# A change to a kernel

A Trainium2 kernel in Tile. Each change is traced through the code before it is run; then its result is given, and at the end why.

## The inputs

From the reference program:

~~~python
D_MODEL = 1024
BATCH = 1
SEQ = 512
DEPTH = 2
N_MIXERS = 2
D_FF = ((8 * D_MODEL // 3 + 127) // 128) * 128
HALF_STEP = 0.5
RMS_EPS = 1e-6
MASK_VALUE = -1e30
NSA_HEAD_DIM = 64
NSA_HEADS = D_MODEL // NSA_HEAD_DIM
NSA_KV_HEADS = NSA_HEADS // 4
NSA_GROUP = NSA_HEADS // NSA_KV_HEADS
CMP_BLOCK = 32
CMP_STRIDE = 16
CMP_HIDDEN = NSA_HEAD_DIM
SEL_BLOCK = 64
N_SELECT = 16
WINDOW = 512
Q_BLOCK = 32
FORCED_SCORE = 1e4
NSA_IN = NSA_HEADS * NSA_HEAD_DIM + 6 * NSA_KV_HEADS * NSA_HEAD_DIM + 3 * NSA_HEADS
RWKV_HEAD_DIM = 64
RWKV_HEADS = D_MODEL // RWKV_HEAD_DIM
DECAY_LORA = max(32, int(round(1.8 * D_MODEL ** 0.5 / 32)) * 32)
AAA_LORA = max(32, int(round(1.8 * D_MODEL ** 0.5 / 32)) * 32)
GATE_LORA = max(32, int(round(0.6 * D_MODEL ** 0.8 / 32)) * 32)
GN_EPS = 64e-5
RWKV_IN = 3 * D_MODEL + DECAY_LORA + AAA_LORA + GATE_LORA
kernel_name = 'hybrid_nsa_rwkv7_macaron_sandwich'
_first_inputs = setup_inputs
_narrow_inputs = setup_inputs
~~~

The reference program's inputs, by name, type and shape:

~~~text
x: float32 [1, 512, 1024]
ffn1_norm_pre: float32 [2, 1024]
ffn1_w_gu: float32 [2, 1024, 5632]
ffn1_w_down: float32 [2, 2816, 1024]
ffn1_norm_post: float32 [2, 1024]
mix_norm_pre: float32 [2, 1024]
nsa_w_in: float32 [1, 1024, 2608]
nsa_pe_k: float32 [1, 32, 64]
nsa_w_ck1: float32 [1, 32, 64, 64]
nsa_w_ck2: float32 [1, 64, 64]
nsa_pe_v: float32 [1, 32, 64]
nsa_w_cv1: float32 [1, 32, 64, 64]
nsa_w_cv2: float32 [1, 64, 64]
nsa_w_out: float32 [1, 1024, 1024]
rwkv_mu: float32 [1, 6, 1024]
rwkv_w_in: float32 [1, 1024, 3360]
rwkv_w0: float32 [1, 1024]
rwkv_w_w2: float32 [1, 64, 1024]
rwkv_a0: float32 [1, 1024]
rwkv_w_a2: float32 [1, 64, 1024]
rwkv_w_g2: float32 [1, 160, 1024]
rwkv_k_k: float32 [1, 1024]
rwkv_k_a: float32 [1, 1024]
rwkv_r_k: float32 [1, 16, 64]
rwkv_gn_w: float32 [1, 1024]
rwkv_gn_b: float32 [1, 1024]
rwkv_w_out: float32 [1, 1024, 1024]
mix_norm_post: float32 [2, 1024]
ffn2_norm_pre: float32 [2, 1024]
ffn2_w_gu: float32 [2, 1024, 5632]
ffn2_w_down: float32 [2, 2816, 1024]
ffn2_norm_post: float32 [2, 1024]
~~~

## The kernel

This version passes the check below. Parts that the changes do not touch are left out, as marked.

~~~python
import math
from itertools import chain
from contextlib import ExitStack
import numpy as np
import concourse.bass as bass
import concourse.tile as tile
from concourse import mybir
from concourse.masks import make_identity
F32 = mybir.dt.float32
F32R = mybir.dt.float32r
AF = mybir.ActivationFunctionType
OP = mybir.AluOpType
AX = mybir.AxisListType
PSUM = bass.MemoryType.PSUM
P = 128
S = 512
D = 1024
KT = D // P
FF = 2816
FT = FF // P
NB = S // P
CH = 1024
TAIL = 3
NRAW = 3
NW = 4
# ... lines 26 to 29 left out
C = 64
GN_EPS = 64e-5
# ... lines 32 to 40 left out
NSP = 9
NSQ = 5
NPT = 6
def weave(first, *others, every=1):
    for i, _ in enumerate(first):
        for g in others:
            if i % every == 0:
                next(g, None)
class Fill:
    def __init__(self, *gs):
        self.all = (i for g in gs for i in g)
# ... lines 52 to 56 left out
class Net:
    def __init__(self, ctx, tc, io):
        self.tc, self.nc, self.io = tc, tc.nc, io
        nc = self.nc
        self.const = ctx.enter_context(tc.tile_pool(name="const", bufs=1))
        self.act = ctx.enter_context(tc.tile_pool(name="act", bufs=1))
        self.ps = ctx.enter_context(tc.tile_pool(name="ps", bufs=4, space=PSUM))
        dram = ctx.enter_context(tc.tile_pool(name="park", bufs=1, space=bass.MemoryType.DRAM))
        self.hpark = dram.tile([S, D], F32, name="hpark")
        self.dram = dram
        self.ident = self.const.tile([P, P], F32, name="ident")
        self.mhalf = self.const.tile([P, 16], F32, name="mhalf")
        nc.vector.memset(self.mhalf, -0.5)
        self.wpool = ctx.enter_context(tc.tile_pool(name="wpool", bufs=1))
        self.chunk = 0
        self.stack = []
        self.turn = {}
        self.kinds = KINDS
        self.pins = {}
        self.first = []
    def cst(self, name):
        c0, n, rows = CONST[name]
# ... lines 79 to 83 left out
    def pop(self, n=1):
        for _ in range(n):
            self.stack.pop().__exit__(None, None, None)
# ... lines 87 to 104 left out
        self.slots = self.push("slots")
    def bank(self, kind="bank"):
        k = self.kinds[kind]
        i = self.turn.get(kind, 0)
        self.turn[kind] = i + 1
        tag = f"p{k[i % len(k)]}"
        return self.ps.tile([P, 512], F32, tag=tag, name=tag, bufs=1)
    def slot(self, dtype=F32, shape=(P, S)):
        return self.slots.tile(list(shape), dtype, tag="slot", name="slot", bufs=self.nslots)
    def small(self, shape, name, bufs=4, dtype=F32):
        return self.work.tile(list(shape), dtype, tag=name, name=name, bufs=bufs)
# ... lines 116 to 133 stand in the diff
            (eng or nc.vector).tensor_sub(lo, raw, hi.bitcast(F32))
        return raw, hi, lo
    def ahead(self, c0):
        c, self.chunk = self.chunk, c0
        for _ in range(4):
            raw = self.raw_weights()
            hi, lo = [[self.slot(F32R) for _ in range(2)] for _ in range(2)]
            for i in range(2):
                self.split(raw[:, S * i:S * i + S], hi[i], lo[i])
            self.first.append((raw, hi, lo))
        self.chunk = c
    def gain(self, name, i, tag):
        g = self.hpool.tile([P, D], F32, tag=tag, name=tag)
        self.nc.sync.dma_start(out=g, in_=self.io[name][i:i + 1, :].to_broadcast([P, D]))
# ... lines 148 to 155 stand in the diff
    def xn(self):
        return self.work.tile([P, D], F32, name="xn", bufs=4)
    def early_pair(self):
        t = self.xn().bitcast(F32R)
        return t[:, 0:S], t[:, S:2 * S]
    def junk(self):
        return self.small([P, 512], "junk", 1)
    def rstd(self, src, half=1.0):
        nc = self.nc
        ss = self.small([P, 2], "ss")
        for q in range(2):
            nc.scalar.activation(self.junk(), src[q], AF.Square, scale=1.0 / (half * math.sqrt(D)),
                                 accum_out=ss[:, q:q + 1])
        r = self.small([P, 2], "rstd")
        nc.vector.tensor_scalar(r[:, 0:1], ss[:, 0:1], ss[:, 1:2], 1e-6 / half ** 2, op0=OP.add, op1=OP.add)
        nc.gpsimd.tensor_tensor(r[:, 1:2], r[:, 0:1], self.mhalf[:, 0:1], op=OP.pow)
        return r[:, 1:2]
    def prenorm(self, b, g, alone=False):
        nc = self.nc
        lo, hi = [slice(q * 512, q * 512 + 512) for q in range(2)]
# ... lines 176 to 184 left out
    def by_feat(self, x, q, kind):
        t = self.bank(kind)
        for j in range(4):
            kt = q * 4 + j
            self.nc.tensor.transpose(t[:, j * P:(j + 1) * P], x[:, kt * P:(kt + 1) * P], self.ident)
        return t.rearrange("p (k c) -> p k c", k=4)
    def to_feat(self, b, x, xh, xl, kind=None):
        for q in range(2):
            tv = self.by_feat(x, q, kind or ("bank", "bank", "sc", "pt")[b])
            ks, tb = slice(q * 4, q * 4 + 4), slice(b * P, b * P + P)
# ... lines 195 to 205 left out
    def to_x(self, name, i, g=None):
        xh = self.act.tile([P, KT, S], F32R, name="xh")
        xl = self.act.tile([P, KT, S], F32R, name="xl")
        g = g or self.gain(name, i, "gpre")
        def after(b, alone=False):
            self.to_feat(b, self.prenorm(b, g, alone), xh, xl)
        return xh, xl, after
    def feat_tile(self, out, xh, xl, w=None, ts=slice(0, S)):
        raw, hi, lo = w or self.weights()
        part = lambda t, k: t[k // 4][:, P * (k % 4):P * (k % 4) + P] if isinstance(t, list) else t[:, P * k:P * k + P]
        for kt in range(KT):
# ... lines 217 to 223 left out
        pb = [self.bank() for _ in range(4)]
        for th in range(2):
# ... lines 226 to 228 left out
    def tok_proj(self, n, src, gpost, half, after, ahead=False):
# ... lines 230 to 292 left out
        sa, sb = self.xn(), self.xn()
        s1, s2, s3, s4 = sa[:, 512:1024], sa[:, 0:512], sb[:, 0:512], sb[:, 512:1024]
        ws = []
        def pair(src, n):
            hi = self.wpool.tile([P, CH], F32R, name="whi", bufs=NW)
# ... lines 298 to 308 left out
        def prod(bank, w, h, x, more=False):
# ... lines 310 to 312 left out
        A, B, E = [self.bank(k) for k in ("sa", "sb", "se")]
        p, q = [self.small([P, S], "sp", NSQ) for _ in range(2)]
        p1, p2, q1, q2 = p[:, 0:H], p[:, H:S], q[:, 0:H], q[:, H:S]
# ... lines 316 to 331 left out
    def ffn(self, xh, xl, gpost, after, ahead=False):
# ... lines 333 to 357 left out
    def nsa(self, xh, xl):
        nc, io = self.nc, self.io
# ... lines 360 to 391 left out
            cw[t] = [self.wpool.tile([P, CH], F32, tag="raw", name="raw", bufs=NRAW).rearrange("p (i c) -> p i c", i=16),
                     loc.tile([P, 16], F32, name=f"cpe{t}"), loc.tile([64, P], F32, name=f"cw2{t}")]
# ... lines 394 to 521 left out
        def turned(g):
            tp = self.bank()
            for b in range(NB):
                nc.tensor.transpose(tp[:, b * P:b * P + P], scs[g][:, b].rearrange("p u n -> p (u n)"), self.ident)
            pcts[g] = scs[g].rearrange("p b u n -> p (b u n)")
            nc.scalar.activation(pcts[g], tp, AF.Copy)
            yield
        def biases(g):
            for u in range(4):
                t = loc.tile([P, S], F32, name="bias", bufs=NBIAS)
# ... lines 532 to 581 left out
        def combine(g):
# ... lines 583 to 594 left out
            for j in range(2):
# ... lines 596 to 602 left out
                for br, dst in ((0, y), (1, o[:, 1, j])):
                    bc = self.bank("sc")
# ... lines 605 to 609 left out
        def steps(*gs):
            for g in gs:
                yield from g
# ... lines 613 to 620 left out
        self.kinds = NSA_KINDS
        bias, sums, ps, os = {}, {}, {}, {}
        fill = Fill(vproj(), gproj(), compressed(0), qproj(2), turned(0), qproj(3), compressed(1), kproj(1, 0), turned(1),
# ... lines 624 to 627 left out
        for r, (g, b, _, brs) in enumerate(rounds):
            ahead, m = iter(()), 0
            if r + 1 < len(rounds):
                f, c, items, _ = rounds[r + 1]
# ... lines 632 to 650 left out
        self.kinds = KINDS
        self.pop(2)
        return opair
    def to_u(self, name, i):
        u = self.act.tile([P, KT, S], F32, tag="xh", name="xh")
        g = self.gain(name, i, "gpre")
        def after(b):
            x = self.prenorm(b, g)
            for q in range(2):
                tv = self.by_feat(x, q, "bank" if b < 2 else ("sc", "pt")[b - 2])
                o = u[:, q * 4:q * 4 + 4, b * P:(b + 1) * P]
                if q or b < 2:
                    self.nc.scalar.activation(o, tv, AF.Copy)
                else:
                    self.nc.vector.tensor_copy(o, tv)
        return u, after
    def rwkv(self, u, layer):
        nc, io = self.nc, self.io
        KAPPA = math.exp(-0.5)
# ... lines 670 to 676 stand in the diff
        vp = self.push("rwkv")
        big = lambda: vp.tile([P, D], F32, tag="big", name="big", bufs=8)
        two = lambda: vp.tile([P, D], F32, tag="two", name="two", bufs=2)
        ab = lambda: vp.tile([P, 4 * D], F32, tag="ab", name="ab", bufs=4)
        tmp = lambda: vp.tile([P, S], F32, name="tmp", bufs=4)
        halves = lambda t: [t.bitcast(F32R)[:, S * i:S * i + S] for i in range(2)]
        self.xn = big
        self.junk = lambda: vp.tile([P, 512], F32, tag="tb", name="junk", bufs=2)
        prm = vp.tile([P, 19 * KT], F32, name="prm")
        nc.sync.dma_start(out=prm[:, 0:12 * KT], in_=io["rwkv_prm"])
        mu = lambda i, kt: prm[:, i * KT + kt:i * KT + kt + 1]
        omu = lambda i, kt: mu(13 + i, kt)
        par = lambda i, j: prm[:, (6 + i) * KT + j:(6 + i) * KT + j + 1]
        W0, A0, KK, KA, RK, GB, OKA = range(7)
        for d, s, n in ((6 + OKA, 6 + KA, 1), (13, 0, 6)):
            nc.vector.tensor_scalar(prm[:, d * KT:(d + n) * KT], prm[:, s * KT:(s + n) * KT], -1.0, 1.0,
# ... lines 693 to 701 stand in the diff
        nc.sync.dma_start(out=ind.rearrange("p k h -> p (k h)"), in_=self.cst("ind"))
        sel = vp.tile([64, CH], F32R, name="sel")
        st = big()
        nc.sync.dma_start(out=st[0:64], in_=self.cst("sel"))
        nc.gpsimd.tensor_copy(sel, st[0:64])
        keep = big()[:, 0:S]
        nc.vector.memset(keep, 1.0)
        nc.vector.memset(keep[:, 0:S:C], 0.0)
        vpark = self.dram.tile([S, D], F32, name="vpark")
        gpark = self.dram.tile([P + 32, S], F32, name="gpark")
# ... lines 712 to 714 left out
        pc = vp.tile([P, KT, NC], F32, name="pc")
        bonx = vp.tile([P, NC, KT, 2], F32, name="bonx")
        v3 = lambda t: t.rearrange("p (c t) -> p c t", t=C)
        turn = [0]
        def either():
            turn[0] += 1
            return nc.vector if turn[0] % 3 else nc.gpsimd
        def mix(i, kt, eng):
            t = big()
            h, l = halves(t)
            x = vp.tile([P, S], F32, tag="tb", name="tb", bufs=2)
            nc.scalar.activation(x, u[:, kt, :], AF.Copy, scale=omu(i, kt))
            nc.vector.scalar_tensor_tensor(x[:, 1:], u[:, kt, 0:S - 1], mu(i, kt), x[:, 1:], op0=OP.mult, op1=OP.add)
            nc.scalar.activation(h, x, AF.Copy)
            eng.tensor_sub(l, x, h.bitcast(F32))
            return h, l
        AB = [[ab().rearrange("p (j c t) -> p j c t", j=4, c=NC) for _ in range(2)] for _ in range(2)]
        sides = lambda j: [t[:, j % 4] for t in AB[j // 4]]
        def decay():
            self.chunk = base
            view = lambda t: t.rearrange("p (k c) -> p k c", k=KT)
            w = view(self.raw_weights())
            wm = [view(self.wpool.tile([P, CH], F32R, name="whi", bufs=NW).bitcast(F32)) for _ in range(2)]
            for r in range(2):
                for i, t in zip((16 + r, 3 + r), wm):
                    m = prm[:, i * KT:(i + 1) * KT].rearrange("p (k o) -> p k o", o=1).to_broadcast([P, KT, 64])
                    nc.vector.tensor_tensor(t[:, :, own[r]], w[:, :, own[r]], m, op=OP.mult)
            pb = self.bank()
            for th in range(2):
                t0 = HS * th
                for kt in range(KT):
                    nc.tensor.matmul(pb[:, t0:t0 + HS], wm[0][:, kt, :], u[:, kt, t0:t0 + HS],
                                     start=kt + th == 0, stop=False, skip_group_check=True)
                t1 = max(t0, 1)
                for kt in range(KT):
                    nc.tensor.matmul(pb[:, t1:t0 + HS], wm[1][:, kt, :], u[:, kt, t1 - 1:t0 + HS - 1],
                                     start=False, stop=th == 1 and kt == KT - 1, skip_group_check=True)
                yield
            xs = halves(big())
            t = tmp()
            nc.scalar.activation(t[0:64], pb[0:64], AF.Tanh)
            for r, src in enumerate((t[0:64], pb[64:128])):
                nc.scalar.activation(xs[r][own[r]], src, AF.Copy)
                nc.vector.tensor_sub(xs[r][own[1 - r]], src, xs[r][own[r]].bitcast(F32))
            self.chunk = base + 3
            w2 = [self.weights() for _ in range(2)]
            for j in range(KT):
                js = slice(j * P, j * P + P)
# ... lines 763 to 781 stand in the diff
            for n, r0, pb in zip((P, 32), (0, P), pbs):
# ... lines 783 to 793 stand in the diff
                em = v3(tmp())
                nc.scalar.activation(em, cum, AF.Exp, scale=kap[:, 0:1])
                nc.scalar.activation(A[:, :, C:], cum, AF.Exp, scale=kap[:, 1:2])
                nc.gpsimd.tensor_mul(A[:, :, 0:C], aa, em)
                nc.vector.tensor_scalar(aa, aa, par(KA, j), par(OKA, j), op0=OP.mult, op1=OP.add)
# ... lines 799 to 811 stand in the diff
                            xs[kt] = mix(i, kt, eng())
                        for n in range(4):
                            ns, ws = slice(P * n, P * n + P), slice(512 * kk + P * n, 512 * kk + P * n + P)
                            if i == 2:
# ... lines 816 to 862 stand in the diff
                    c = HC * th + q % HC
                    for e in range(2):
                        nc.tensor.matmul(gb[own[e], q, :], B[own[e], c, 0:C], A[own[e], c, 0:C], start=True, stop=True)
                gs = vp.tile([P, 2 * HC, C], F32, tag="tb", name="tb", bufs=2)
                nc.vector.tensor_tensor(gs, gb, mask, op=OP.mult)
                nc.sync.dma_start(out=md[th][8 * jp:8 * jp + 8].rearrange("q e s t -> (e s) q t"), in_=gs)
# ... lines 869 to 890 stand in the diff
                    t = vp.tile([P, 256], F32, name="tmpi")[:, 0:n * m].rearrange("p (i k) -> p i k", i=n)
                    nc.gpsimd.tensor_tensor(t, ms[:, j, j + 1:32].rearrange("p (i o) -> p i o", o=1).to_broadcast([P, n, m]),
# ... lines 893 to 911 stand in the diff
                    for i in range(16):
                        for e in range(2):
                            r1, r2 = slice(64 * e, 64 * e + 32), slice(64 * e + 32, 64 * e + 64)
                            q = 16 * h + i
                            if w == 0:
                                nc.tensor.matmul(zv[r2, i, :], mt[r1, i, 32:64], t11[r1, q, :], start=True, stop=True)
                            else:
                                nc.tensor.matmul(zv[r1, i, :], z[r2, q, :], mt[r2, i, 32:64], start=True, stop=True)
                    for e in range(2):
                        r1, r2 = slice(64 * e, 64 * e + 32), slice(64 * e + 32, 64 * e + 64)
                        if w == 0:
# ... lines 923 to 929 stand in the diff
        def bonus():
            bon = self.bank("bon")
            for j in range(KT):
                A, B = sides(j)
                pr = tmp()
                nc.vector.scalar_tensor_tensor(v3(pr), A[:, :, C:], par(RK, j), B[:, :, C:], op0=OP.mult, op1=OP.mult)
                for b in range(NB):
                    nc.tensor.matmul(bon[:, 16 * b + 2 * j:16 * b + 2 * j + 2], pr[:, b * P:b * P + P],
                                     ind[:, j, 2 * j:2 * j + 2], start=True, stop=True)
                yield
            for b in range(NB):
                for r in range(2):
                    nc.vector.tensor_copy(bonx[hi, 2 * b + r].rearrange("p k e -> p (k e)"),
                                          bon[64 * r:64 * r + 64, 16 * b:16 * b + 16])
            yield
        def value(g, b, acc):
            t = tmp()
            if b % 2:
                nc.vector.tensor_copy(t, acc)
# ... lines 949 to 1058 stand in the diff
            raw, wh, wl = self.weights()
            gh, gl = halves(big())
            t = tmp()
            nc.sync.dma_start(out=t, in_=gpark[0:P])
            self.split(t, gh, gl)
            raw = self.raw_weights()
            wr, gr, t = self.wpool.tile([P, CH], F32R, name="whi", bufs=NW), halves(big())[0], tmp()
            for i in range(3):
                nc.sync.dma_start(out=t[32 * i:32 * i + 32], in_=gpark[P:P + 32])
            for x, y, q in ((wr, raw, 2), (gr, t, 1)):
                qs = slice(32 * q, 32 * q + 32)
                nc.scalar.activation(x[0:96], y[0:96], AF.Copy)
                nc.vector.tensor_sub(x[qs], y[qs], x[qs].bitcast(F32))
            terms = ((wh, gh), (wh, gl), (wl, gh), (wr[0:96], gr[0:96]))
            for jp in range(4):
                if jp % 2 == 0:
                    prs = ab().bitcast(F32R).rearrange("p (i w t) -> p i w t", i=4, w=2)
                ys = [tmp() for _ in range(2)]
# ... lines 1077 to 1083 stand in the diff
                        nc.scalar.activation(v3(ys[e][:, HS * th:HS * th + HS]), tv[:, :, e, :], AF.Identity,
                                             bias=par(GB, 2 * jp + e))
                for e in range(2):
                    i = 2 * jp + e
                    gp = self.bank("fin")
                    for n, (w, x) in enumerate(terms):
                        nc.tensor.matmul(gp, w[:, i * P:i * P + P], x, start=n == 0, stop=n == 3)
                    nc.vector.tensor_mul(ys[e], ys[e], gp)
                    pairs[i] = [prs[:, i % 4, w, :] for w in range(2)]
                    self.split(ys[e], *pairs[i])
                yield
# ... lines 1095 to 1112 stand in the diff
            nc.sync.dma_start(out=g, in_=io[nm][layer:layer + 1, :].to_broadcast([P, D]))
            gains.append(g)
        hh = ab().rearrange("p (b d) -> p b d", b=NB)
        self.h = [hh[:, b] for b in range(NB)]
        for b in range(NB):
            nc.sync.dma_start(out=self.h[b], in_=self.hpark[b * P:b * P + P, :])
        fin = finish()
        off = base + 31
        acc = [self.bank("g") for _ in range(4)]
        for kp in range(KT // 2):
            next(fin, None)
            self.chunk = off + kp
            w = self.weights()
            for kk in range(2):
                kt = 2 * kp + kk
                for b in range(NB):
                    self.mm3(acc[b], [t[:, b * P:b * P + P] for t in pairs[kt]],
                             [t[:, 512 * kk:512 * kk + 512] for t in w[1:]], kt == 0, kt == KT - 1)
        weave(fin)
        self.chunk = off + 4
        ws = [self.weights() for _ in range(4)]
        xh, xl = [self.act.tile([P, KT, S], F32R, tag=t, name=t) for t in ("xh", "xl")]
        self.turn["fin"] = 0
        for b in range(NB):
            other = self.bank("fin")
            for kt in range(KT):
# ... lines 1139 to 1144 left out
        self.kinds = KINDS
# ... lines 1146 to 1156 left out
def pack_nsa(w_in):
    q = pack_cols(w_in, 0, 8)
    kc, vc, ks, _, kw, _ = [pack_cols(w_in, 1024 + 256 * i, 2) for i in range(6)]
# ... lines 1160 to 1169 left out
def _consts():
# ... lines 1171 to 1186 left out
    ind = (h == 2 * p + (i // 64)[:, :, None]).astype(f)
    parts["ind"] = ind.reshape(P, KT * 32)
    sel = np.zeros((P, KT, P), f)
# ... lines 1190 to 1199 left out
CONST = {}
# ... lines 1201 to 1209 left out
    w2 = np.stack([np.concatenate([w, w]) for w in (w_w2, w_a2)])
# ... lines 1211 to 1222 left out
        xh, xl, after = net.to_x("ffn1_norm_pre", 0, g)
# ... lines 1224 to 1302 left out
    io = {k: nc.dram_tensor(f"in_{k}", v.shape, mybir.dt.from_np(v.dtype), kind="ExternalInput").ap()
          for k, v in arrays.items()}
# ... lines 1305 to 1309 left out
~~~

## The check

Each version is built for the chip and then run in the instruction-level simulator with its race detector on. The run must end, and the outputs must be finite and agree with the reference within bounds. A version can fail by a data race, a semaphore race, a deadlock, NaN or inf, wrong values, a read of memory that it has not written, or a refusal by the build. The simulator fills memory that was never written with NaN and refuses most reads of bytes that still belong to an earlier tile. Tile gives a tile its slot at its first write; tiles of one tag take their slots in the order in which the code first writes them, while other ready work may be reordered; a deadlock over slots is found when the kernel is built. The race detector takes semaphore waits and drains, with what follows from them, as order. Queue order serves between TensorE's matmuls and transposes, except in the row-tile case below; on another engine it does not order a compute instruction's write after an earlier compute instruction's read, whatever the distance. It also counts as data races, when nothing orders them, two engines on one PSUM bank and 32-partition quadrant, reads included; two matmuls from different row tiles of one tiling mode into one bank and quadrant; and two Pool instructions in which different Q7 cores both read or both write the same 16 partitions, the cores being counted from each operand's start partition. A wait on an engine's compute instruction covers its earlier compute instructions. Most reads of SBUF or PSUM bytes last written under another tensor's name are refused, padding included.

## Change 1, to the kernel above

~~~diff
--- before.py
+++ after.py
@@ -116,18 +116,19 @@
     def raw_weights(self, raw=None):
         if raw is None:
             raw = self.wpool.tile([P, CH], F32, name="raw", bufs=NRAW)
-        self.nc.sync.dma_start(out=raw, in_=self.io["wpack"][self.chunk])
+        self.last_raw = self.nc.sync.dma_start(out=raw, in_=self.io["wpack"][self.chunk])
         self.chunk += 1
         return raw
-    def weights(self, eng=None, pins=()):
+    def weights(self, eng=None, pins=(), raw=None):
         nc = self.nc
-        raw = self.raw_weights()
+        if raw is None:
+            raw = self.raw_weights()
         hi = self.wpool.tile([P, CH], F32R, name="whi", bufs=NW)
         lo = self.wpool.tile([P, CH], F32R, name="wlo", bufs=NW)
         with ExitStack() as ctx:
             for a, _ in pins:
                 ctx.enter_context(self.tc.issue_after(a.ins))
-            nc.scalar.activation(hi, raw, AF.Copy)
+            self.last_hi = nc.scalar.activation(hi, raw, AF.Copy)
         with ExitStack() as ctx:
             for _, b in pins:
                 ctx.enter_context(self.tc.issue_after(b.ins))
@@ -148,8 +149,9 @@
         return g
     def mm3(self, out, lhs, rhs, start, stop, more=False):
         for i, (a, b) in enumerate(((0, 0), (0, 1), (1, 0))):
-            self.nc.tensor.matmul(out, lhs[a], rhs[b], start=start and i == 0, stop=stop and i == 2,
-                                  skip_group_check=more)
+            m = self.nc.tensor.matmul(out, lhs[a], rhs[b], start=start and i == 0, stop=stop and i == 2,
+                                      skip_group_check=more)
+        return m
     def split(self, src, hi, lo, eng=None):
         i = self.nc.scalar.activation(hi, src, AF.Copy)
         return i, (eng or self.nc.vector).tensor_sub(lo, src, hi.bitcast(F32))
@@ -670,7 +672,7 @@
         NC, HC, HS = S // C, S // C // 2, S // 2
         base = self.chunk
         self.kinds = {"bank": (0, 1, 2, 3, 4, 5), "low": (3, 4, 5, 6), "ot": (6, 7), "bon": (7,), "iv": (6, 7),
-                      "g": (0, 1, 2, 3), "yb": (4, 5), "sb": (6, 7), "fin": (4, 5, 6, 7)}
+                      "g": (0, 1), "tr": (2, 3), "y": (4, 5), "d": (6, 7), "fin": (4, 5, 6, 7)}
         self.kinds.update({f"f{b}": (b, 4 + b) for b in range(NB)})
         self.turn = {}
         self.open_work()
@@ -693,9 +695,6 @@
                                     op0=OP.mult, op1=OP.add)
         own = [slice(0, 64), slice(64, 128)]
         lo, hi = own
-        gnw = vp.tile([P, 512], F32, name="gnw")
-        for e in range(2):
-            nc.sync.dma_start(out=gnw[own[e], :], in_=io["rwkv_gnw"][e:e + 1, :].to_broadcast([64, 512]))
         tri = vp.tile([P, 2 * C], F32, name="tri")
         nc.sync.dma_start(out=tri, in_=self.cst("tri"))
         ind = vp.tile([P, KT, 32], F32, name="ind")
@@ -763,19 +762,20 @@
                 pw, pa = [self.bank("low") for _ in range(2)]
                 for r, out in enumerate((pw, pa)):
                     nc.tensor.matmul(out, w2[r][1][:, js], xs[r], start=True, stop=False)
-                    nc.tensor.matmul(out, w2[r][2][own[r], js], xs[r][own[r]], start=False, stop=True)
+                    nc.tensor.matmul(out, w2[r][2][:, js], xs[r], start=False, stop=True)
                 B = sides(j)[1]
                 nc.scalar.activation(cums[j], pw, AF.Sigmoid, bias=par(W0, j))
                 nc.scalar.activation(B[:, :, C:], v3(pa), AF.Sigmoid, bias=par(A0, j))
                 nc.vector.tensor_tensor_scan(cums[j], keep, cums[j], 0.0, OP.mult, OP.add)
                 yield
+        gx, gs = [], []
         def gate():
             self.chunk = base + 1
             part = lambda t, kt, n: t[:, kt * P:kt * P + n]
             ws = [self.weights() for _ in range(2)]
             pbs = [self.bank() for _ in range(2)]
             for kt in range(KT):
-                x = mix(5, kt, nc.gpsimd)
+                x = gx[kt]
                 for n, w, pb in zip((P, 32), ws, pbs):
                     self.mm3(pb[0:n], [part(t, kt, n) for t in w[1:]], x, kt == 0, kt == KT - 1)
                 yield
@@ -783,11 +783,15 @@
                 t = tmp()
                 nc.scalar.activation(t[0:n], pb[0:n], AF.Sigmoid)
                 nc.sync.dma_start(out=gpark[r0:r0 + n], in_=t[0:n])
+                gs.append(t[0:n, S - 1:S])
         def decays():
             kap = self.small([P, 2], "kap", 1)
             last = sides(KT - 1)[1][:, NC - 1, 2 * C - 1:]
             for i, k in enumerate((KAPPA, -KAPPA)):
                 nc.vector.tensor_scalar(kap[:, i:i + 1], last, 0.0, k, op0=OP.mult, op1=OP.add)
+                for g in gs:
+                    n = g.shape[0]
+                    nc.vector.scalar_tensor_tensor(kap[0:n, i:i + 1], g, 0.0, kap[0:n, i:i + 1], op0=OP.mult, op1=OP.add)
             for j in range(KT):
                 A, B = sides(j)
                 cum, aa = v3(cums[j]), B[:, :, C:]
@@ -799,13 +803,19 @@
                 nc.gpsimd.tensor_mul(aa, aa, em)
                 nc.gpsimd.tensor_copy(pc[:, j, :], A[:, :, 2 * C - 1])
                 yield
-        def dense(i, off, evict, eng, other=iter(())):
+        anchor, raws = {}, {}
+        def load(n):
+            if n not in raws:
+                self.chunk = base + n
+                raws[n] = self.raw_weights()
+            return raws.pop(n)
+        def dense(i, off, evict, eng, other=iter(()), done=None):
             xs = {}
             for g in range(2):
                 acc = [self.bank() for _ in range(4)]
                 for kp in range(KT // 2):
-                    self.chunk = base + off + 4 * g + kp
-                    w = self.weights()
+                    w = self.weights(raw=load(off + 4 * g + kp))
+                    anchor["act"], anchor["sp"] = self.last_hi, self.last_raw
                     for kk in range(2):
                         kt = 2 * kp + kk
                         if g == 0:
@@ -816,47 +826,49 @@
                                 lhs, rhs = [t[:, ns] for t in xs[kt]], [t[:, 512 * kk:512 * kk + 512] for t in w[1:]]
                             else:
                                 lhs, rhs = [t[:, ws] for t in w[1:]], xs[kt]
-                            self.mm3(acc[n], lhs, rhs, kt == 0, kt == KT - 1)
+                            anchor["pe"] = self.mm3(acc[n], lhs, rhs, kt == 0, kt == KT - 1)
                         next(other, None)
                         yield
                 for n in range(4):
                     evict(g, n, acc[n])
                     yield
-        n2 = []
+                if done:
+                    yield from done(g)
+        n2 = {}
         def key(g, n, acc):
             j = 4 * g + n
             A, B = sides(j)
-            if j == 0:
-                n2.append(self.bank("bon"))
+            if n == 0:
+                n2[g] = self.bank("bon")
             sq, kk = tmp(), v3(tmp())
             nc.scalar.activation(sq, acc, AF.Square, scale=par(KK, j))
             nc.scalar.activation(kk, v3(acc), AF.Copy, scale=par(KK, j))
             nc.vector.tensor_mul(B[:, :, C:], B[:, :, C:], v3(acc))
-            nc.tensor.matmul(n2[0][0:32, :], ind[:, j, :], sq, start=j == 0, stop=j == KT - 1)
+            nc.tensor.matmul(n2[g][0:32, :], ind[:, j, :], sq, start=n == 0, stop=n == 3)
             nc.gpsimd.tensor_mul(B[:, :, 0:C], kk, A[:, :, 0:C])
             nc.gpsimd.tensor_copy(A[:, :, 0:1], kk[:, :, 0:1])
             nc.vector.tensor_mul(A[:, :, 1:C], kk[:, :, 1:], A[:, :, C:2 * C - 1])
-        rinv = vp.tile([64, S], F32R, name="rinv")
-        def root():
-            t = tmp()[0:32]
-            nc.scalar.activation(t, n2[0][0:32, :], AF.Sqrt)
+        def root(g, ts=slice(0, S)):
+            t = tmp()[0:32, ts]
+            r = rinv[g][:, ts]
+            nc.scalar.activation(t, n2[g][0:32, ts], AF.Sqrt)
             nc.vector.tensor_scalar(t, t, 1e-12, None, op0=OP.max)
             nc.vector.reciprocal(t, t)
-            self.split(t, rinv[0:32], rinv[32:64])
-        def normalise(th):
-            cs = slice(HC * th, HC * th + HC)
-            for j in range(KT):
-                pb = self.bank("ot")[:, 0:HS]
-                nc.tensor.matmul(pb, sel[:, j * P:j * P + P], rinv[:, HS * th:HS * th + HS], start=True, stop=True)
+            self.split(t, r[0:32], r[32:64])
+        def normalise(g, c0, n):
+            cs, ts = slice(c0, c0 + n), slice(c0 * C, (c0 + n) * C)
+            for j in range(4 * g, 4 * g + 4):
+                pb = self.bank("ot")[:, 0:n * C]
+                nc.tensor.matmul(pb, sel[:, j * P:j * P + P], rinv[g][:, ts], start=True, stop=True)
                 A, B = sides(j)
-                nc.vector.tensor_mul(B[:, cs, 0:C], B[:, cs, 0:C], v3(pb))
-                nc.vector.tensor_mul(A[:, cs, 0:C], A[:, cs, 0:C], v3(pb))
+                for t in (B, A):
+                    nc.vector.tensor_mul(t[:, cs, 0:C], t[:, cs, 0:C], v3(pb))
                 yield
-        md = {}
-        def systems(th):
-            md[th] = self.dram.tile([32, 2, C, C], F32, name=f"md{th}")
+        md = [self.dram.tile([32, 2, C, C], F32, name=f"md{th}") for th in range(2)]
+        rinv = [vp.tile([64, S], F32R, name="rinv") for _ in range(2)]
+        def systems(g, th):
             mask = tri[:, 0:C].rearrange("p (o t) -> p o t", o=1).to_broadcast([P, 2 * HC, C])
-            for jp in range(KT // 2):
+            for jp in range(2 * g, 2 * g + 2):
                 gb = self.bank("ot").rearrange("p (q t) -> p q t", t=C)
                 for q in range(2 * HC):
                     A, B = sides(2 * jp + q // HC)
@@ -869,22 +881,23 @@
                 yield
         inv = [[wide[:, D * (2 * th + h):D * (2 * th + h) + D].rearrange("p (q t) -> p q t", t=C) for h in range(2)]
                for th in range(2)]
-        def invert(th):
-            td = self.dram.tile([2, P, 1024], F32, name=f"td{th}")
-            iv = lambda n: two().rearrange("p (q t) -> p q t", q=32)
-            hq = [slice(0, 16), slice(16, 32)]
-            ms = iv("ms")
-            for k in range(2):
-                ks = slice(32 * k, 32 * k + 32)
-                nc.sync.dma_start(out=ms[64 * k:64 * k + 64], in_=md[th][:, :, ks, ks].rearrange("q e s t -> (q e) s t"))
-            T = iv("T")
-            nc.gpsimd.memset(T, 0.0)
-            nc.gpsimd.memset(T.rearrange("p i k -> p (i k)")[:, 0:1024:33], 1.0)
+        iv = lambda: two().rearrange("p (q t) -> p q t", q=32)
+        hq = [slice(0, 16), slice(16, 32)]
+        Ts = {}
+        def corners(th):
             for h, mt in enumerate(inv[th]):
                 for e in range(2):
                     nc.sync.dma_start(out=mt[64 * e:64 * e + 32, :, 32:64],
                                       in_=md[th][hq[h], e, 0:32, 32:64].rearrange("q s t -> s q t"))
                     nc.gpsimd.memset(mt[64 * e + 32:64 * e + 64, :, 0:32], 0.0)
+        def blocks(th):
+            ms = iv()
+            for k in range(2):
+                ks = slice(32 * k, 32 * k + 32)
+                nc.sync.dma_start(out=ms[64 * k:64 * k + 64], in_=md[th][:, :, ks, ks].rearrange("q e s t -> (q e) s t"))
+            T = Ts[th] = iv()
+            nc.gpsimd.memset(T, 0.0)
+            nc.gpsimd.memset(T.rearrange("p i k -> p (i k)")[:, 0:1024:33], 1.0)
             for j in range(31):
                 n, m = 31 - j, j + 1
                 with self.tc.high_priority():
@@ -893,19 +906,27 @@
                                             T[:, j:j + 1, 0:m].to_broadcast([P, n, m]), op=OP.mult)
                     nc.gpsimd.tensor_tensor(T[:, j + 1:32, 0:m], T[:, j + 1:32, 0:m], t, op=OP.subtract)
                 yield
-            tt = iv("tt")
+        def whole(th):
+            with ExitStack() as ctx:
+                for i in anchor.values():
+                    ctx.enter_context(self.tc.issue_after(i.ins))
+                double(th)
+        def double(th):
+            td = self.dram.tile([2, P, 1024], F32, name=f"td{th}")
+            T = Ts[th]
+            tt = iv()
             nc.scalar.activation(tt, T.rearrange("p i k -> p k i"), AF.Copy)
             nc.sync.dma_start(out=td[1], in_=T.rearrange("p i k -> p (i k)"))
             nc.sync.dma_start(out=td[0], in_=tt.rearrange("p k i -> p (k i)"))
             tv = td.rearrange("w (b q e) (k i) -> w b e k q i", b=2, e=2, k=32)
-            t11 = iv("t11")
+            t11 = iv()
             for e in range(2):
                 nc.sync.dma_start(out=t11[64 * e:64 * e + 32], in_=tv[1, 0, e])
                 for h, mt in enumerate(inv[th]):
                     for k in range(2):
                         r0 = 64 * e + 32 * k
                         nc.sync.dma_start(out=mt[r0:r0 + 32, :, 32 * k:32 * k + 32], in_=tv[0, k, e, :, hq[h], :])
-            z = iv("z")
+            z = iv()
             for w in range(2):
                 for h, mt in enumerate(inv[th]):
                     zv = self.bank("iv").rearrange("p (q t) -> p q t", q=16)
@@ -923,7 +944,6 @@
                             nc.scalar.activation(z[r2, hq[h], :], zv[r2], AF.Copy)
                         else:
                             nc.scalar.activation(mt[r1, :, 32:64], zv[r1], AF.Copy, scale=-1.0)
-                    yield
         def receive(g, n, acc):
             A = sides(4 * g + n)[0]
             nc.vector.tensor_mul(A[:, :, C:], A[:, :, C:], v3(acc))
@@ -949,110 +969,139 @@
             else:
                 nc.scalar.activation(t, acc, AF.Copy)
             nc.sync.dma_start(out=vpark[b * P:b * P + P, 512 * g:512 * g + 512], in_=t)
-        St, yn, bv, lss = {}, {}, {}, {}
-        room = {}
-        def place(k, at, n):
-            return room[0][:, at + n * k:at + n * k + n]
-        def X(hf, c):
-            return place((2 * c + hf) % 4, 0, 512).rearrange("p (j e d) -> p j e d", j=4, e=2)
-        def quad(k, at):
-            return place(k, at, 256).rearrange("p (j d) -> p j d", j=4)
-        def load_step(hf, c):
+        NU, NX = 2 * NC, 6
+        heads = [(j, e) for j in range(4) for e in range(2)]
+        St, yn, bv, Gm, Tt, Y, Dn, rm, vr, vs = [{} for _ in range(10)]
+        mask = vp.tile([P, P], F32, name="mask")
+        nc.vector.tensor_copy(mask, tri)
+        nc.vector.memset(mask[lo, 0:C], 0.0)
+        quad = lambda t: t.rearrange("p (j d) -> p j d", j=4)
+        bc = lambda t: t.rearrange("p (j o) -> p j o", o=1).to_broadcast([P, 4, C])
+        def places():
+            t = self.act.tile([P, KT * S], F32, tag="xh", name="xh")
+            X = [t[:, 512 * i:512 * i + 512].rearrange("p (j e d) -> p j e d", j=4, e=2) for i in range(NX)]
+            nc.gpsimd.memset(t[lo, 0:512 * NX], 0.0)
+            t = t[:, 512 * NX:]
+            for h in range(2):
+                St[h], rm[h] = quad(t[:, 512 * h:512 * h + 256]), quad(t[:, 512 * h + 256:512 * h + 512])
+            more = [tmp() for _ in range(4)]
+            s1 = [quad(more[2][:, 256 * h:256 * h + 256]) for h in range(2)]
+            nc.sync.dma_start(out=more[3][0:64], in_=io["rwkv_gnw"][0:1, :].to_broadcast([64, 512]))
+            nc.sync.dma_start(out=more[3][64:128], in_=io["rwkv_gnw"][1:2, :].to_broadcast([64, 512]))
+            for h in range(2):
+                Y[h], Dn[h] = self.bank("y"), self.bank("d")
+            return X, s1, [quad(more[i // 2][:, 256 * (i % 2):256 * (i % 2) + 256]) for i in range(4)], more[3]
+        def products(u):
+            c, hf = divmod(u, 2)
             A, B = AB[hf]
-            la, lb = lss[hf, c] = [big().rearrange("p (n t) -> p n t", n=8) for _ in range(2)]
-            for e in range(2):
-                nc.sync.dma_start(out=la[lo, e:8:2, :], in_=A[own[e], :, c, :])
             gb = [self.bank("g") for _ in range(2)]
             for j in range(4):
                 for e in range(2):
                     nc.tensor.matmul(gb[e][:, j * P:j * P + P], B[own[e], j, c, :], A[own[e], j, c, :],
                                      start=True, stop=True)
-            mask = tri.rearrange("p (o t) -> p o t", o=1).to_broadcast([P, 4, P])
+            return gb
+        def masked(u, gb):
+            gm = Gm[u] = big().rearrange("p (e j t) -> p e j t", e=2, j=4)
             for e in range(2):
-                gv = gb[e].rearrange("p (j t) -> p j t", j=4)
-                nc.vector.tensor_tensor(la[hi, e:8:2, :], gv[hi], mask[hi], op=OP.mult)
-                nc.vector.tensor_tensor(lb[lo, 4:8, C * e:C * e + C], gv[lo, :, C:], mask[lo, :, C:], op=OP.mult)
-            tp = self.bank("g")
+                nc.vector.tensor_tensor(gm[:, e], gb[e].rearrange("p (j t) -> p j t", j=4),
+                                        mask.rearrange("p (o t) -> p o t", o=1).to_broadcast([P, 4, P]), op=OP.mult)
+        def turned(u):
+            c, hf = divmod(u, 2)
+            if hf == 0:
+                Tt[c] = big()
+            tp = self.bank("tr")
             for j in range(4):
-                nc.tensor.transpose(tp[:, j * P:j * P + P], B[:, j, c, :], self.ident)
-            nc.scalar.activation(lb[:, 0:4, :], tp.rearrange("p (j t) -> p j t", j=4), AF.Copy)
-        def open_step(hf, c):
-            x = X(hf, c)
-            if c == 0:
-                nc.gpsimd.memset(x[lo], 0.0)
-            nc.sync.dma_start(out=x[hi].rearrange("p j e d -> p (j e d)"),
+                nc.tensor.transpose(tp[:, j * P:j * P + P], AB[hf][1][:, j, c, :], self.ident)
+            nc.scalar.activation(Tt[c][:, 512 * hf:512 * hf + 512], tp, AF.Copy)
+        def given(u, x):
+            c, hf = divmod(u, 2)
+            out = quad(Dn[hf][:, 0:256])
+            for j, e in heads:
+                nc.tensor.matmul(out[own[e], j, :], Gm[u][:, e, j, 0:C], x[:, j, e, :], start=j == 0, stop=c == 0 and j == 3,
+                                 skip_group_check=True)
+        def cycle(u, X, s1, bvs, gw):
+            c, hf = divmod(u, 2)
+            now, old = 0 <= u < NU, 0 <= u - 1 < NU
+            lc, lh = divmod(u - 1, 2)
+            if old:
+                x = X[(u - 1) % NX]
+                sa = quad(Dn[lh][:, 256:512])
+                for j, e in heads:
+                    nc.tensor.matmul(sa[own[e], j, :], inv[lc // HC][lh][own[e], HC * j + lc % HC, :], rm[lh][own[e], j, :],
+                                     start=True, stop=True)
+                for e in range(2):
+                    nc.scalar.activation(x[lo, :, e, :], sa[own[e]], AF.Copy)
+            if now:
+                A = AB[hf][0]
+                if c:
+                    for i, out in ((0, quad(Dn[hf][:, 0:256])), (C, quad(Y[hf][:, 0:256]))):
+                        for j, e in heads:
+                            nc.tensor.matmul(out[own[e], j, :], A[own[e], j, c, i:i + C], St[hf][own[e], j, :],
+                                             start=i > 0 and j == 0, stop=i == 0 and j == 3, skip_group_check=True)
+                nc.scalar.activation(rm[hf], quad(Dn[hf][:, 0:256]), AF.Copy, scale=-1.0)
+            if old:
+                if lc < NC - 1:
+                    ds = quad(Dn[lh][:, 256:512])
+                    for j, e in heads:
+                        nc.tensor.matmul(ds[own[e], j, :], Tt[lc][:, 512 * lh + P * j + C * e:512 * lh + P * j + C * e + C],
+                                         x[:, j, e, :], start=True, stop=True)
+                y = quad(Y[lh][:, 0:256])
+                for j, e in heads:
+                    nc.tensor.matmul(y[own[e], j, :], Gm[u - 1][:, e, j, C:], x[:, j, e, :], start=lc == 0 and j == 0, stop=j == 3,
+                                     skip_group_check=True)
+                if lc < NC - 1:
+                    t = ds
+                    if lc:
+                        t = s1[lh]
+                        nc.vector.tensor_add(t, St[lh], ds)
+                    pcb = pc[:, 4 * lh:4 * lh + 4, lc:lc + 1].to_broadcast([P, 4, C])
+                    nc.vector.tensor_mul(St[lh], t, pcb)
+                sm = self.small([P, 4], "gs")
+                nc.vector.tensor_reduce(sm, y, axis=AX.X, op=OP.add)
+                nc.vector.tensor_scalar(sm, sm, -1.0 / C, None, op0=OP.mult)
+            if u + 1 < NU:
+                given(u + 1, X[(u + 1) % NX])
+                d, h = divmod(u + 1, 2)
+                bv[u + 1] = bvs[(u + 1) % 4]
+                for e in range(2):
+                    bx = bonx[hi, d, 4 * h:4 * h + 4, e:e + 1].to_broadcast([64, 4, C])
+                    nc.gpsimd.tensor_tensor(bv[u + 1][own[e]], X[(u + 1) % NX][hi, :, e, :], bx, op=OP.mult)
+            k = u - 2
+            if 0 <= k < NU:
+                vr[k] = self.small([P, 4], "gv")
+                for j in range(4):
+                    nc.scalar.activation(self.small([P, C], "gsq", 2), yn[k][:, j, :], AF.Square, accum_out=vr[k][:, j:j + 1])
+                nc.vector.tensor_scalar(vr[k], vr[k], 1.0 / C, GN_EPS, op0=OP.mult, op1=OP.add)
+                vs[k] = self.small([P, 4], "gr")
+                nc.gpsimd.tensor_tensor(vs[k], vr[k], self.mhalf[:, 0:4], op=OP.pow)
+            k = u - 3
+            if 0 <= k < NU:
+                nc.vector.tensor_tensor(yn[k], yn[k], bc(vs[k]), op=OP.mult)
+                nc.vector.tensor_tensor(yn[k], yn[k], gw.rearrange("p (k d) -> p k d", k=KT)[:, 4 * (k % 2):4 * (k % 2) + 4, :],
+                                        op=OP.mult)
+                nc.gpsimd.tensor_tensor(yn[k], yn[k], bv[k], op=OP.add)
+            if u + 2 < NU:
+                turned(u + 2)
+                masked(u + 2, products(u + 2))
+            if old:
+                th, cl = divmod(lc, HC)
+                if cl == 0:
+                    yt[th, lh] = (two if th else big)().rearrange("p (c j d) -> p c j d", c=HC, j=4)
+                yn[u - 1] = yt[th, lh][:, cl]
+                for j in range(4):
+                    nc.scalar.activation(yn[u - 1][:, j, :], y[:, j, :], AF.Identity, bias=sm[:, j:j + 1])
+        yt = {}
+        def fetch(u, X):
+            c, hf = divmod(u, 2)
+            nc.sync.dma_start(out=X[u % NX][hi].rearrange("p j e d -> p (j e d)"),
                               in_=vpark[c * C:c * C + C, hf * 512:hf * 512 + 512])
-            bv[hf, c] = quad((2 * c + hf) % 4, 2048)
-            for e in range(2):
-                bx = bonx[hi, c, 4 * hf:4 * hf + 4, e:e + 1].to_broadcast([64, 4, C])
-                nc.gpsimd.tensor_tensor(bv[hf, c][own[e]], x[hi, :, e, :], bx, op=OP.mult)
-        def step(hf, c):
-            th, cl = divmod(c, HC)
-            heads = [(j, e) for j in range(4) for e in range(2)]
-            x = X(hf, c)
-            la, lb = lss[hf, c]
-            yb = self.bank("yb")[:, 0:256].rearrange("p (j d) -> p j d", j=4)
-            sb = self.bank("sb").rearrange("p (w j d) -> p w j d", w=2, j=4)
-            sa, ds = sb[:, 0], sb[:, 1]
-            for j, e in heads:
-                nc.tensor.matmul(ds[own[e], j, :], la[:, 2 * j + e, 0:C], x[:, j, e, :], start=True, stop=True)
-            rhs = quad(hf, 3072)
-            nc.scalar.activation(rhs, ds, AF.Copy, scale=-1.0)
-            for j, e in heads:
-                nc.tensor.matmul(yb[own[e], j, :], la[:, 2 * j + e, C:], x[:, j, e, :], start=j == 0, stop=False)
-            for j, e in heads:
-                nc.tensor.matmul(sa[own[e], j, :], inv[th][hf][own[e], HC * j + cl, :], rhs[own[e], j, :],
-                                 start=True, stop=True)
-            for e in range(2):
-                nc.scalar.activation(x[lo, :, e, :], sa[own[e]], AF.Copy)
-            if c < NC - 1:
-                for j, e in heads:
-                    nc.tensor.matmul(ds[own[e], j, :], lb[:, j, C * e:C * e + C], x[:, j, e, :], start=True, stop=True)
-                pcb = pc[:, 4 * hf:4 * hf + 4, c:c + 1].to_broadcast([P, 4, C])
-                xn = X(hf, c + 1)
-                s1 = quad(hf, 3584)
-                t = ds
-                if c:
-                    nc.vector.tensor_add(s1, s1, ds)
-                    t = s1
-                for e in range(2):
-                    nc.vector.tensor_mul(xn[lo, :, e, :], t[own[e]], pcb[own[e]])
-                (nc.gpsimd if c else nc.vector).tensor_mul(s1, t, pcb)
-            for j, e in heads:
-                nc.tensor.matmul(yb[own[e], j, :], lb[lo, 4 + j, C * e:C * e + C], x[lo, j, e, :], start=False, stop=j == 3)
-            if cl == 0:
-                yn[th, hf] = (two if th else big)().rearrange("p (c j d) -> p c j d", c=HC, j=4)
-            nc.scalar.activation(yn[th, hf][:, cl], yb, AF.Copy)
-        def norm(hf, c):
-            th, cl = divmod(c, HC)
-            bc = lambda t: t.rearrange("p (j o) -> p j o", o=1).to_broadcast([P, 4, C])
-            yc = yn[th, hf][:, cl]
-            sm = self.small([P, 4], "gs")
-            nc.vector.tensor_reduce(sm, yc, axis=AX.X, op=OP.add)
-            nc.vector.tensor_scalar(sm, sm, -1.0 / C, None, op0=OP.mult)
-            nc.vector.tensor_tensor(yc, yc, bc(sm), op=OP.add)
-            sq = self.small([P, 4, C], "gsq", 1)
-            nc.scalar.activation(sq, yc, AF.Square)
-            vr = self.small([P, 4], "gv")
-            nc.vector.tensor_reduce(vr, sq, axis=AX.X, op=OP.add)
-            nc.vector.tensor_scalar(vr, vr, 1.0 / C, GN_EPS, op0=OP.mult, op1=OP.add)
-            rs = self.small([P, 4], "gr")
-            nc.gpsimd.tensor_tensor(rs, vr, self.mhalf[:, 0:4], op=OP.pow)
-            nc.vector.tensor_tensor(yc, yc, bc(rs), op=OP.mult)
-            nc.vector.tensor_tensor(yc, yc, gnw.rearrange("p (k d) -> p k d", k=KT)[:, 4 * hf:4 * hf + 4, :], op=OP.mult)
-            nc.gpsimd.tensor_tensor(yc, yc, bv[hf, c], op=OP.add)
-        def run():
-            for c in range(NC):
-                for hf in range(2):
-                    load_step(hf, c)
-                    open_step(hf, c)
-                with self.tc.high_priority():
-                    for hf in range(2):
-                        step(hf, c)
-                        if c:
-                            norm(hf, c - 1)
-            for hf in range(2):
-                norm(hf, NC - 1)
+        def run(X, s1, bvs, gw):
+            E = mybir.EngineType
+            with self.tc.manual_schedule(engines={E.PE, E.DVE, E.Activation, E.Pool}):
+                for u in range(-1, NU + 3):
+                    if u >= 1 and u + NX - 1 < NU:
+                        fetch(u + NX - 1, X)
+                    cycle(u, X, s1, bvs, gw)
         pairs = {}
         def finish():
             self.chunk = base + 29
@@ -1077,7 +1126,7 @@
                 for th in range(2):
                     tp = self.bank("fin")
                     for c in range(HC):
-                        yv = yn[th, jp // 2][:, c, 2 * (jp % 2):2 * (jp % 2) + 2, :]
+                        yv = yt[th, jp // 2][:, c, 2 * (jp % 2):2 * (jp % 2) + 2, :]
                         nc.tensor.transpose(tp[:, c * P:c * P + P], yv.rearrange("p j d -> p (j d)"), self.ident)
                     tv = tp.rearrange("p (c e t) -> p c e t", c=HC, e=2)
                     for e in range(2):
@@ -1095,18 +1144,38 @@
         def steps(*gs):
             for g in gs:
                 yield from g
-        weave(decay())
-        weave(gate())
-        weave(steps(dense(1, 5, key, either, decays())))
-        root()
-        weave(steps(normalise(0), systems(0)))
+        low = decay()
+        next(low)
+        gx.extend(mix(5, kt, nc.vector) for kt in range(KT))
+        weave(low, gate())
         vec = lambda: nc.vector
-        fill = steps(normalise(1), systems(1), dense(0, 13, receive, vec), bonus(), dense(2, 21, value, vec))
-        weave(invert(0), fill)
-        weave(invert(1), fill)
+        def heads_of(g):
+            if g == 0:
+                root(0)
+                yield from normalise(0, 0, NC)
+                yield from steps(systems(0, 0), systems(0, 1))
+        weave(steps(dense(1, 5, key, vec, decays(), heads_of)))
+        for th in range(2):
+            root(1, slice(HS * th, HS * th + HS))
+            weave(normalise(1, HC * th, HC))
+            weave(systems(1, th))
+            corners(th)
+        weave(blocks(0), dense(0, 13, receive, vec))
+        weave(bonus())
+        fill = dense(2, 21, value, vec)
+        for _ in range(9):
+            next(fill)
+        whole(0)
+        weave(blocks(1), fill)
         weave(fill)
-        room[0] = self.act.tile([P, KT * S], F32, tag="xh", name="xh")
-        run()
+        X, *places = places()
+        for u in range(NX):
+            fetch(u, X)
+        for u in range(2):
+            turned(u)
+            masked(u, products(u))
+        whole(1)
+        run(X, *places)
         gains = []
         for nm in ("mix_norm_post", "ffn2_norm_pre"):
             g = big()
~~~

### Trace

1. The diff, hunk by hunk.
 - `raw_weights`/`weights`/`mm3`: keep handles (`last_raw`, `last_hi`, the last matmul); `raw=` is optional.
 - `kinds`: "g" p0-1, "tr" p2-3, "y" p4-5, "d" p6-7 replace "g", "yb", "sb".
 - `gnw` tile removed; its rows now load into a `tmp` tile.
 - `decay`: the second low matmul takes all 128 rows.
 - `gate`: eight mixes made beforehand in `gx`; `gs` feeds `kap` times 0.0.
 - `dense`: `load`, `anchor`, `done`.
 - `key`/`root`/`normalise`/`systems`: split by group g; two `rinv` tiles; `n2[g]` on p7.
 - `invert` becomes `corners`, `blocks`, `whole`/`double`, with `issue_after` on anchors.
 - The recurrence becomes `cycle(u)` over 16 units: X ring of NX=6, `bvs` of 4, `St`, `rm`, Y and Dn banks, `big` tiles for Gm and Tt, `big` and `two` tiles for yt, in `manual_schedule`.
 - `finish` reads `yt`; the driver is reordered.

2. Does the `decay` matmul change values? `w2` is stacked `[w, w]`, and `xs[r]` holds a rounded half and its remainder in the other half. The lo weight now multiplies their sum, which is a slightly more exact product. Both matmuls span K=128, so no row tile changes.

3. Can the eight early mixes starve `big` (8 slots)? Printed tiles are `st`, `keep`, gx0 to gx7, then decay's `xs`. `st` frees after the copy into `sel`; `keep` stays until the last scan. gx0 to gx6 fit, and gx7 needs gx0 released by `x = gx[kt]` at kt=0. That matmul needs gate's weights and banks p1, p2, and not gx7 or `xs`. gx1's release then serves `xs`. The wait chain has an exit, given that other ready work may move ahead; lines 712 to 714, where `cums` is made, are left out.

4. Does gate finish? `low` has 2+8 yields, one consumed by `next(low)`, leaving nine. Gate takes kt 0 to 7 in eight of them and its tail in the ninth. `gs` is therefore filled before `decays` starts. The 0.0 product uses operands both starting at partition 0, and sigmoid outputs are finite.

5. `rinv` has two tiles under one name, so probably one slot. `rinv[0]` is read last in `normalise(0, 0, NC)`, before `root(1, ...)` writes `rinv[1]`. For g=0 the other rows of `n2` are zero, giving 1e12 after the reciprocal; `sel` is zero there, so the product stays finite. `n2[0]` in p7 is read by `root(0)` before "ot" reaches p7.

6. `two` has 2 slots. `blocks(0)` takes ms and T; `double` takes tt after ms, t11 after T's copy and store, z after tt's store. `blocks(1)` then takes those of t11 and z. Anchors are earlier instructions of the same engines, so no edge points back. `whole(1)` precedes `run`, so "iv" tiles on p6-7 are written before Dn.

7. `big` during `run`: Gm holds units u, u+1, u+2 after unit u-1's y; Tt holds two chunks; `yt[0,*]` holds two. The sum is 7 of 8. Unit 1 is built in the prelude and again in cycle(-1), where `u + 2` is 1. The extra tile has no later reader and the second `turned(1)` rewrites equal data, so this is only waste.

8. PSUM accumulation. `given(u+1)` opens Dn[(u+1)%2][:, 0:256] with start at j=0 per 64-partition half. The Trainium skill's PSUM page says a first matmul clears the bits of the whole bank in its quadrants, so does a sa or ds start break the open group? At cycle u the sa and ds on that same bank belong to unit u-1 and precede `given(u+1)`. At cycle u+1, the old unit u uses the other Dn bank, and `A` times `St` then accumulates on intact bits. Y holds no other group. Values survive.

9. X ring: is a fetched slot free? The prelude fetches units 0 to 5. `run` has
 `if u >= 1 and u + NX - 1 < NU: fetch(u + NX - 1, X)` followed by `cycle(u, ...)`.
 At u=1 this fetches unit 6 into `X[6 % 6]` = X[0], rows `hi`. Then cycle(1) has old true and `x = X[(u - 1) % NX]` = X[0]. Its y matmul takes `Gm[0][:, e, j, C:]` with `x[:, j, e, :]` over 128 partitions, so the hi rows carry unit 6's v in place of unit 0's. The ds matmul does the same through Tt. Tile tracks the DMA write as preceding these reads, so the wrong data is ordered, with no race.

10. Does some line preserve unit 0's v? `given(0)` reads X[0] at cycle -1, and its result in rm is right. But the hi rows of Gm[:, C:] are the key products, kept where `mask`, copied from `tri`, keeps them, and Tt's hi rows are the transposed keys; both need that unit's v afterwards. `vpark` still holds it, but no line fetches it again; in SBUF no copy of v exists except `bv`, which is scaled by `bonx`.
 Middle trip u=5: fetch(10) fills X[4], and cycle(5) reads X[4] as unit 4. Last fetching trip u=10: fetch(15) fills X[3], and cycle(10) reads X[3] as unit 9. Units 0 to 9 are all wrong, and the state St inherits it from the first chunk.

11. `bvs` has four places. Cycle u writes `bvs[(u + 1) % 4]` when u+1 < 16; further down, `k = u - 3` adds `bv[k]`, which is `bvs[(u - 3) % 4]`, the same place. At u=3, bv[4] overwrites bv[0] before bv[0] is added to `yn[0]`. At u=14 bv[15] overwrites bv[11]. The bonus of units 0 to 11 is therefore another unit's: a second ordered overwrite.

12. Remaining reads. X's lo rows are zeroed by the memset in `places`, and `mask[lo, 0:C]` is zero, so `given` meets no NaN. `tmp` is fully held by `more` (4 of 4), but `run` asks for none. VectorE inputs have at most one PSUM tensor each, as in `tensor_add(t, St[lh], ds)`. Pool touches only SBUF. `gsq`, `gnw` and `rinv` changes do not raise space notably. What `manual_schedule` checks is not printed.

13. Weighing. The X overwrite at u=1 is certain on every schedule because trace order makes it a dependency; the `bvs` overwrite is equally certain. Both yield finite, ordered, wrong data in the RWKV output. Step 3's slot wait is only a possible earlier failure. The forecast is wrong values.

Verdict before the run: it gives wrong values (chance of passing: 4 in 100).

### Result

The version deadlocked.

~~~text
DeadlockException: Deadlock detected!
Tile p1_18903 (needed by I-18975, InstMatmult from kernel.py::152) is waiting for a slot of tag 'p1' (without tag= or offset=, a tile's tag is its name) of pool 'ps' (bufs=1); all of that tag's slots are held by p1_18901.
Tile whi_19179 (needed by I-19181, InstActivation from kernel.py::131) is waiting for a slot of tag 'whi' (without tag= or offset=, a tile's tag is its name) of pool 'wpool' (bufs=4); all of that tag's slots are held by whi_18962, whi_19024, whi_19087, whi_19149.
Tile raw_19195 (needed by I-19196, InstDMACopy from kernel.py::119) is waiting for a slot of tag 'raw' (without tag= or offset=, a tile's tag is its name) of pool 'wpool' (bufs=3); all of that tag's slots are held by raw_19177, raw_19183, raw_19189.
If the tiles on a line above must be live at the same time, raise bufs= for their tag or give some of them another tag.
  line 1375, in kernel: with tile.TileContext(nc, schedule_with_timeline_sim=True) as tc:
~~~

## Trying a fix

The message says tile p1_18903, needed by I-18975 (a matmul of `mm3`), waits for the only slot of tag p1, held by p1_18901. The change narrowed kind "g" from banks 0 to 3 to `(0, 1)`, but the closing projection still runs `acc = [self.bank("g") for _ in range(4)]`. Its tiles are p0, p1, p0, p1; `acc[1]` keeps p1 until `postnorm` has read it, after the loop, while `acc[3]` needs p1 at kt 0. The whi_19179 and raw_19195 waits are likely the weights piling up behind it. A repair can supply four distinct banks; widening "g" would let it overlap "tr", so a kind of its own serves. The ordered overwrites of steps 9 and 11 stand behind this fault and are mended too.

~~~diff
--- before.py
+++ after.py
@@ -673,5 +673,6 @@
         base = self.chunk
         self.kinds = {"bank": (0, 1, 2, 3, 4, 5), "low": (3, 4, 5, 6), "ot": (6, 7), "bon": (7,), "iv": (6, 7),
-                      "g": (0, 1), "tr": (2, 3), "y": (4, 5), "d": (6, 7), "fin": (4, 5, 6, 7)}
+                      "g": (0, 1), "tr": (2, 3), "y": (4, 5), "d": (6, 7), "fin": (4, 5, 6, 7),
+                      "acc": (0, 1, 2, 3)}
         self.kinds.update({f"f{b}": (b, 4 + b) for b in range(NB)})
         self.turn = {}
@@ -1060,4 +1061,10 @@
                 nc.vector.tensor_reduce(sm, y, axis=AX.X, op=OP.add)
                 nc.vector.tensor_scalar(sm, sm, -1.0 / C, None, op0=OP.mult)
+            k = u - 3
+            if 0 <= k < NU:
+                nc.vector.tensor_tensor(yn[k], yn[k], bc(vs[k]), op=OP.mult)
+                nc.vector.tensor_tensor(yn[k], yn[k], gw.rearrange("p (k d) -> p k d", k=KT)[:, 4 * (k % 2):4 * (k % 2) + 4, :],
+                                        op=OP.mult)
+                nc.gpsimd.tensor_tensor(yn[k], yn[k], bv[k], op=OP.add)
             if u + 1 < NU:
                 given(u + 1, X[(u + 1) % NX])
@@ -1075,10 +1082,4 @@
                 vs[k] = self.small([P, 4], "gr")
                 nc.gpsimd.tensor_tensor(vs[k], vr[k], self.mhalf[:, 0:4], op=OP.pow)
-            k = u - 3
-            if 0 <= k < NU:
-                nc.vector.tensor_tensor(yn[k], yn[k], bc(vs[k]), op=OP.mult)
-                nc.vector.tensor_tensor(yn[k], yn[k], gw.rearrange("p (k d) -> p k d", k=KT)[:, 4 * (k % 2):4 * (k % 2) + 4, :],
-                                        op=OP.mult)
-                nc.gpsimd.tensor_tensor(yn[k], yn[k], bv[k], op=OP.add)
             if u + 2 < NU:
                 turned(u + 2)
@@ -1100,7 +1101,7 @@
             with self.tc.manual_schedule(engines={E.PE, E.DVE, E.Activation, E.Pool}):
                 for u in range(-1, NU + 3):
+                    cycle(u, X, s1, bvs, gw)
                     if u >= 1 and u + NX - 1 < NU:
                         fetch(u + NX - 1, X)
-                    cycle(u, X, s1, bvs, gw)
         pairs = {}
         def finish():
@@ -1188,5 +1189,5 @@
         fin = finish()
         off = base + 31
-        acc = [self.bank("g") for _ in range(4)]
+        acc = [self.bank("acc") for _ in range(4)]
         for kp in range(KT // 2):
             next(fin, None)
~~~

The four accumulators get p0 to p3, apart from "fin" on p4 to p7, so the first wait ends and the weights behind it can move. The fetch now follows the last read of unit u-1, and each bonus is added before its place is written again; both only reorder, with no new space. The remaining risk is a race or a wrong value that the build failure hid, since the simulator has not yet run this version. Passing is somewhat likelier than not. Chance of passing: 66 in 100.

The patched version passed the check.

The run confirms that the patched version builds and gives right values in the simulator; it was not run on a chip. The patch cures the deadlock. The hunks for steps 9 and 11 were never run alone, so the run does not prove the need for either. "likely" marks a guess about the whi and raw waits alone, which leans partly on left-out lines; the wait for p1 is in the message and in the printed code.

## Why change 1 failed

A kind is a list of one-slot tags: `bank` picks `k[i % len(k)]` with `bufs=1`, and a slot frees only when its tile's accesses are done. A kind can therefore hold only as many open tiles as its list has banks, though one tile may carry several sums. That rule is in the code and in the message. Before the change the four banks of "g" protected the projection's four sums.

A second rule is about order, and rests on the code alone: Tile keeps program order between conflicting accesses to the same bytes of one tile, so a place reused inside a tile has to be read for the last time before the line that refills it. Ordered the other way, the data is wrong without a race. The lines traced in steps 9 and 11 break this rule.

On a chip. The build stops while the instructions are being ordered, so no program exists and nothing reaches a chip.

The trace in hindsight. Step 1 noted that `"g"` became p0-1, and no later step looked at who else asks for it. The place missed is `acc = [self.bank("g") for _ in range(4)]`, printed in the kernel's listing after `fin = finish()` and, in the diff of change 1, outside every hunk. No step counted the tiles that an unchanged caller holds open at once.

Step 13 was therefore wrong to leave step 3's wait as the only possible earlier failure. What steps 9 to 11 say of the X and `bvs` overwrites agrees with the code, but no run reached those lines unmended: the build stopped first, and the patched version removes both.

To carry over. When a change shrinks the bank list behind a kind, search all callers of that kind, unchanged ones included, and count the tiles each holds open at once against the list's length.
